# A change to a kernel

A Trainium2 kernel in Tile for eight cores. Each change is traced through the code before it is run; then its result is given, and at the end why.

## The inputs

From the reference program:

~~~python
D_MODEL = 1024
BATCH = 1
SEQ = 512
DEPTH = 1
FOX_HEADS = 8
FOX_HEAD_DIM = 64
FOX_WIDTH = FOX_HEADS * FOX_HEAD_DIM
FOX_Q_BLOCK = 128
MOBA_HEADS = 8
MOBA_HEAD_DIM = 64
MOBA_WIDTH = MOBA_HEADS * MOBA_HEAD_DIM
MOBA_BLOCK = 256
MOBA_TOPK = 3
MOBA_Q_CHUNK = 16
MLSTM_HEADS = 4
MLSTM_QK_DIM = 64
MLSTM_V_DIM = 128
MLSTM_QK_WIDTH = MLSTM_HEADS * MLSTM_QK_DIM
MLSTM_V_WIDTH = MLSTM_HEADS * MLSTM_V_DIM
MLSTM_CHUNK = 64
MLSTM_CONV = 4
N_BRANCHES = 3
BRANCH_WIDTH = 512
RMS_EPS = 1e-6
NEG = -1e30
SPLIT_SIZES = (
    FOX_WIDTH, FOX_WIDTH, FOX_WIDTH, FOX_WIDTH, FOX_HEADS,
    MOBA_WIDTH, MOBA_WIDTH, MOBA_WIDTH, MOBA_WIDTH,
    2 * MLSTM_QK_WIDTH, MLSTM_V_WIDTH, MLSTM_V_WIDTH, MLSTM_V_WIDTH,
    MLSTM_HEADS, MLSTM_HEADS,
    N_BRANCHES * D_MODEL,
)
IN_WIDTH = int(sum(SPLIT_SIZES))
SPLIT_POINTS = tuple(int(v) for v in np.cumsum(SPLIT_SIZES)[:-1])
kernel_name = "hybrid_fox_moba_mlstm_gated_parallel"
_drawn_inputs = setup_float32
def setup_float32(seed: int = 0) -> dict:
    key = jax.random.key(0)
    ks = jax.random.split(key, 12)
    f32 = jnp.float32
    x = jax.random.normal(ks[0], (BATCH, SEQ, D_MODEL), f32)
    norm_g = 1.0 + 0.02 * jax.random.normal(ks[1], (DEPTH, D_MODEL), f32)
    w_in = jax.random.normal(ks[2], (DEPTH, D_MODEL, IN_WIDTH), f32) * D_MODEL ** -0.5
    fox_b_f = (jnp.linspace(1.0, 4.0, FOX_HEADS, dtype=f32)[None, :]
               + 0.05 * jax.random.normal(ks[3], (DEPTH, FOX_HEADS), f32))
    mlstm_conv_w = jax.random.normal(ks[4], (DEPTH, MLSTM_CONV, 2 * MLSTM_QK_WIDTH), f32) * MLSTM_CONV ** -0.5
    mlstm_b_i = 0.1 * jax.random.normal(ks[5], (DEPTH, MLSTM_HEADS), f32)
    mlstm_b_f = (jnp.linspace(3.0, 6.0, MLSTM_HEADS, dtype=f32)[None, :]
                 + 0.05 * jax.random.normal(ks[6], (DEPTH, MLSTM_HEADS), f32))
    mlstm_head_g = 1.0 + 0.02 * jax.random.normal(ks[7], (DEPTH, MLSTM_V_WIDTH), f32)
    w_branch = jax.random.normal(ks[8], (DEPTH, N_BRANCHES, BRANCH_WIDTH, D_MODEL), f32) * BRANCH_WIDTH ** -0.5
    w_out = jax.random.normal(ks[9], (DEPTH, D_MODEL, D_MODEL), f32) * (0.5 * D_MODEL ** -0.5)
    final_norm_g = 1.0 + 0.02 * jax.random.normal(ks[10], (D_MODEL,), f32)
    return {"x": x, "norm_g": norm_g, "w_in": w_in, "fox_b_f": fox_b_f,
            "mlstm_conv_w": mlstm_conv_w, "mlstm_b_i": mlstm_b_i, "mlstm_b_f": mlstm_b_f,
            "mlstm_head_g": mlstm_head_g, "w_branch": w_branch, "w_out": w_out,
            "final_norm_g": final_norm_g}
def setup_float32(seed=0):
    import zlib
    import numpy as np
    out = dict(_drawn_inputs(seed))
    spreads = {}
    factors = {'norm_g': 7.118, 'mlstm_b_i': 8.0, 'mlstm_head_g': 8.0, 'final_norm_g': 2.92}
    for name, (base, spread) in spreads.items():
        noise = np.random.default_rng([zlib.crc32(name.encode()), seed]).standard_normal(out[name].shape)
        drawn = base * np.exp(spread * noise) if base else spread * noise
        out[name] = __import__('jax').numpy.asarray(drawn.astype(out[name].dtype))
    for name, factor in factors.items():
        out[name] = (out[name] * factor).astype(out[name].dtype)
    return out
def setup_inputs():
    return {k: jnp.asarray(v).astype(jnp.bfloat16) for k, v in setup_float32(0).items()}
~~~

## The kernel

This version passes the check below. Lines that stand in the diff are not repeated here, as marked.

~~~python
import numpy as np
import concourse.bass as bass
from concourse import mybir
from concourse.libnrt import PhysicalAddress, get_dma_mask_from_physical, logical_to_physical_core_id
ALU = mybir.AluOpType
AF = mybir.ActivationFunctionType
ET = mybir.EngineType
BF = mybir.dt.bfloat16
F32 = mybir.dt.float32
FH = mybir.dt.float16
AX = mybir.AxisListType
NEG = -1e30
GROUP = [list(range(8))]
OFF = dict(aq=0, ak=512, av=1024, az=1536, af=2048, bq=2056, bk=2568, bv=3080, bz=3592,
           cq=4104, ck=4360, cv=4616, co=5128, cz=5640, ci=6152, cf=6156, g=6160)
def input_shard_spec():
# ... lines 17 to 23 stand in the diff
        "mlstm_head_g": (None, e),
        "w_branch": (None, None, None, e),
    }
def _tables():
    rows = np.zeros((8, 512), np.float16)
    sel = np.zeros((8, 8), np.float32)
    k = np.arange(512, dtype=np.float32)
    for h in range(8):
        rows[h] = (2.0 ** -(h + 1.0)) * k
        sel[h, h // 2 * 2:h // 2 * 2 + 2] = 1.0
    return rows, sel
def kernel(tc, ins, outs):
    nc = tc.nc
    V, S, P, T, D = nc.vector, nc.scalar, nc.gpsimd, nc.tensor, nc.sync
    x = ins["x"][0]
    w = ins["w_in"][0]
    rows_np, sel_np = _tables()
    t_rows = nc.inline_tensor(rows_np, name="t_rows")
    t_sel = nc.inline_tensor(sel_np, name="t_sel")
    def after(inst, dep, sync=True):
        kind = mybir.DependencyClass.Sync if sync else mybir.DependencyClass.NoSync
        tc.add_manual_dep(inst.ins, dep.ins.name, mybir.DependencyInfo(kind, mybir.DependencyReason.DATA), reason="hold")
    with tc.sbuf_pool(name="sb", bufs=1) as pool, tc.psum_pool(name="ps", bufs=8) as pp, \
            tc.manual_schedule(engines={ET.PE, ET.Activation, ET.DVE, ET.SP}):
        def sb(shape, dt=BF, name=None):
            return pool.tile(shape, dt, name=name)
        def ps(shape=(128, 512), dt=F32):
            return pp.tile(list(shape), dt, name="ps", tag="ps")
        def allgather(out, src, stream):
            with tc.collective(replica_groups=GROUP, shared_outs=[out], sems=1, stream=stream) as cc:
                (recv,) = cc.sems
                send = cc.remote_dma_broadcast_einops(out, src, remote_sem=recv, repeat="R p f -> S p R f")
                cc.wait_inc(recv, send, acquire=[out])
            return send
        kF = sb([128, 512], FH, name="kF")
        qF = sb([128, 512], FH, name="qF")
        kM = sb([128, 512], FH, name="kM")
        qM = sb([128, 512], FH, name="qM")
        def gather(outs_, srcs, stream):
            with tc.collective(replica_groups=GROUP, shared_outs=outs_, sems=len(outs_), stream=stream) as cc:
                for arm in tc.SwitchCoreId([ET.Pool], n=128):
                    rank = arm.logical % 8
                    chip = arm.logical - rank
                    def addr(r):
                        return PhysicalAddress.from_phys(logical_to_physical_core_id(chip + r))
                    def route(r):
                        return get_dma_mask_from_physical(addr(r).phys, addr(0).phys)
                    to = addr(0)
                    for out, src, recv in zip(outs_, srcs, cc.sems):
                        cc.remote_dma(out[:, rank], src, remote_sem=recv, pid=to.pnc, routing_id=to.rid, dma_engine_mask=route(rank))
                    if rank == 0:
                        for out, recv in zip(outs_, cc.sems):
# ... lines 76 to 82 stand in the diff
        wv = sb([128, 8, 208], name="wv")
        S.preload_act_table_set("natural_log_exp_and_others")
        wrm = sb([128, 512], name="wrm")
        V.memset(wrm[:], 1.0)
        ones_f = sb([128, 128], F32, name="ones_f")
        V.memset(ones_f[:], 1.0)
        zero_f = sb([128, 128], F32, name="zero_f")
        V.memset(zero_f[:], 0.0)
        idf = sb([128, 128], F32, name="idf")
        tri = sb([128, 128], FH, name="tri")
        ones_h = sb([128, 128], FH, name="ones_h")
        V.memset(ones_h[:], 1.0)
        V.memset(kM[64:66, :], 0.0)
        V.memset(qM[64:66, :], 0.0)
        mask = sb([128, 128], name="mask")
        idb = sb([128, 128], name="idb")
        P.affine_select(idb[:], wrm[:, 0:128], [[1, 128]], ALU.is_equal, 0.0, base=0, channel_multiplier=-1)
        P.affine_select(idf[:], ones_f[:], [[1, 128]], ALU.is_equal, 0.0, base=0, channel_multiplier=-1)
        idh = sb([128, 128], FH, name="idh")
        P.affine_select(mask[:], zero_f[:], [[-1, 128]], ALU.is_ge, NEG, base=0, channel_multiplier=1)
        tri_i = P.affine_select(tri[:], ones_h[:], [[1, 128]], ALU.is_ge, 0.0, base=0, channel_multiplier=-1)
        brow = sb([128, 3], name="brow")
        for j, nm in enumerate(("fox_b_f", "mlstm_b_f", "mlstm_b_i")):
            after(P.dma_start(out=brow[:, j:j + 1], in_=ins[nm][:, :].broadcast_to([128, 1])), tri_i, False)
        ones_r = sb([1, 128], name="ones_r")
        mhalf = sb([128, 4], F32, name="mhalf")
        lnc = sb([128, 3], F32, name="lnc")
        def wload(dst, off, width):
            return D.dma_start(out=dst, in_=w[:, bass.ds(off, width)].rearrange("(k p) c -> p k c", p=128))
        wfl = sb([128, 16], name="wfl")
        wload(wv[:, :, 0:64], pid * 64 + OFF["av"], 64)
        fcols = w[bass.ds(pid * 128, 128), 1024:9232].rearrange("p (g c) -> p g c", g=2)[:, :, 1024:1032]
        D.dma_start(out=wfl[:].rearrange("p (g c) -> p g c", g=2), in_=fcols)
        for n, c in enumerate(("bv", "cv")):
            wload(wv[:, :, n * 64 + 64:n * 64 + 128], pid * 64 + OFF[c], 64)
        cw = sb([4, 128], name="cw")
        cwd = ins["mlstm_conv_w"][0]
        D.dma_start(out=cw[:].rearrange("t (g c) -> t g c", g=2), in_=cwd.rearrange("t (g c) -> t g c", g=2)[:, :, bass.ds(hp * 64, 64)])
        wc = sb([128, 8, 128], name="wc")
        w_hold = wload(wc[:, :, 0:64], hp * 64 + OFF["cq"], 64)
        wload(wc[:, :, 64:128], hp * 64 + OFF["ck"], 64)
        wq = sb([128, 8, 128], name="wq")
        wload(wq[:, :, 0:64], pid * 64 + OFF["aq"], 64)
        wload(wq[:, :, 64:128], pid * 64 + OFF["bq"], 64)
        wk = sb([128, 8, 128], name="wk")
        wload(wk[:, :, 0:64], pid * 64 + OFF["ak"], 64)
        wload(wk[:, :, 64:128], pid * 64 + OFF["bk"], 64)
        D.dma_start(out=kM[64:65, :], in_=t_rows[bass.ds(pid, 1), :])
        sel = sb([128, 8], F32, name="sel")
        D.dma_start(out=sel[:], in_=t_sel[bass.ds(pid, 1), :].broadcast_to([128, 8]))
        grow = sb([1, 64], name="grow")
        D.dma_start(out=grow[:], in_=ins["mlstm_head_g"][:, :])
        wz = sb([128, 8, 256], name="wz")
        for n, c in enumerate(("co", "az", "bz", "cz")):
            wload(wz[:, :, n * 64:(n + 1) * 64], pid * 64 + OFF[c], 64)
        wg = sb([128, 3, 8, 128], name="wg")
        for n in (2, 0, 1):
            wload(wg[:, n], pid * 128 + (OFF["g"] + n * 1024), 128)
        wbr = ins["w_branch"][0]
        wbc = sb([128, 8, 128], name="wbc")
        for h in range(2):
            D.dma_start(out=wbc[h * 64:(h + 1) * 64], in_=wbr[2].rearrange("(r p) d -> p r d", p=64))
        wba = sb([128, 8, 128], name="wba")
        for n in range(2):
            D.dma_start(out=wba[n * 64:(n + 1) * 64], in_=wbr[n].rearrange("(r p) d -> p r d", p=64))
        wo = sb([128, 8, 1024], name="wo")
        wor = ins["w_out"][0].rearrange("(r p) e -> p r e", p=128)
        for q in range(4):
            D.dma_start(out=wo[:, 2 * q:2 * q + 2], in_=wor[:, 2 * q:2 * q + 2])
# ... lines 152 to 158 stand in the diff
        va = sb([128, 4, 3, 65], name="va")
        warm = ps()
        for j in range(4):
            T.matmul(warm[:], wrm[:, 0:128], wrm[:], start=True, stop=True)
        gcol = sb([128, 8], F32, name="gcol")
        gcol_p = ps((128, 8), BF)
        ss1 = sb([64, 2], F32, name="ss1")
        jka = sb([64, 512], name="jka")
        jkb = sb([64, 512], name="jkb")
        x_p = ps((128, 8, 64), BF)
        T.transpose(gcol_p[:], gn8[:], idb[0:8, 0:8])
        for k in range(8):
            T.transpose(x_p[:, k], xs[:, k * 128:(k + 1) * 128], idb[0:64, 0:64])
        S.activation(jka[:], xs[:, 0:512], AF.Square, accum_out=ss1[:, 0:1])
        V.memset(lnc[:, 1:2], float(np.log(32.0)))
        V.tensor_tensor_reduce(jkb[:], xs[:, 512:1024], xs[:, 512:1024], 1.0, 1024e-6, ALU.mult, ALU.add, accum_out=ss1[:, 1:2])
        V.tensor_copy(gcol[:], gcol_p[:])
        ln1 = sb([64, 1], F32, name="ln1")
        rs1 = sb([64, 1], F32, name="rs1")
        S.activation(ln1[:], ss1[:, 0:1], AF.Ln, bias=ss1[:, 1:2])
        S.activation(rs1[:], ln1[:], AF.Exp, bias=lnc[0:64, 1:2], scale=-0.5)
        hT = [sb([128, 8, 4, 64], FH, name=f"hT{h}") for h in range(2)]
        colr = sb([64, 8, 1], F32, name="colr")
        allgather(wv[:, :, 192:208], wfl[:], "w")
        for h in range(2):
            hs = sb([128, 4, 64], FH, name=f"hs{h}")
            ev = V.tensor_tensor(hs[:], x_p[:, h * 4:h * 4 + 4], gcol[:, h * 4:h * 4 + 4].unsqueeze(2).broadcast_to([128, 4, 64]), ALU.mult)
            allgather(hT[h][:].rearrange("p r k t -> p r (k t)"), hs[:].rearrange("p k t -> p (k t)"), f"h{h}")
            if h == 0:
                allgather(colr[:], rs1[:], "r")
        V.tensor_copy(idh[:], idf[:])
        vpid = V.partition_id()
        vhp = V.snap(vpid // 2)
        idb2 = sb([128, 128], name="idb2")
        V.memset(ones_r[:], 1.0)
        V.memset(mhalf[:], -0.5)
        V.memset(lnc[:, 0:1], float(np.log(2.0)))
        V.memset(lnc[:, 2:3], 1024e-6)
        after(w_hold, ev)
        V.tensor_scalar(idb2[:], idf[:], 2.0, None, ALU.mult)
        V.memset(qF[64:66, :], 1.0)
        V.memset(qF[64:65, :], 64.0)
        V.memset(qM[64:65, :], 1.0)
        V.memset(cqs[:, 0:3], 0.0)
        V.memset(va[:, :, :, 64:65], 2.0)
        vall = [sb([64, 8, 256], name=f"vall{h}") for h in range(4)]
        pair4 = sb([128, 4, 32], F32, name="pair4")
        V.tensor_reduce(pair4[:, 0, :], idf[:].rearrange("p (q t) -> p t q", q=4), AX.X, ALU.add)
        for q in range(1, 4):
            V.tensor_copy(pair4[:, q, :], pair4[:, 0, :])
        def hk(k):
            return hS[k // 4][:, :, k % 4, :]
        def tok_mm(out, i, rhs, ks, stop):
            for k in ks:
                for e in range(2):
                    T.matmul(out[e * 64:(e + 1) * 64, :], hT[k // 4][:, 2 * i + e, k % 4, :], rhs[:, k, :], start=(k == 0),
                             stop=(stop and k == 7))
        warm2 = ps()
        for j in range(10):
            T.matmul(warm2[:], wrm[:, 0:128], wrm[:], start=True, stop=True)
        def v_mm(i, half):
            tok_mm(a_p[i], i, wv, range(half * 4, half * 4 + 4), True)
        def c_mm(q, wt, ks):
            for k in ks:
                T.matmul(q[:], wt[:, k, :], hk(k), start=(k == 0), stop=(k == 7))
        a_p = [ps((128, 208)) for i in range(4)]
        for i in range(4):
            v_mm(i, 0)
        dgr = sb([64, 8, 64], FH, name="dgr")
        V.tensor_tensor(dgr[:], idh[0:64, 0:64].unsqueeze(1).broadcast_to([64, 8, 64]), colr[:].broadcast_to([64, 8, 64]), ALU.mult)
        rcol = sb([128, 4], F32, name="rcol")
        rhalf = sb([128, 4], F32, name="rhalf")
        for z in range(2):
            V.tensor_copy(rcol[z * 64:(z + 1) * 64, :], colr[:].rearrange("p (i e) o -> p e (i o)", e=2)[:, z])
        r_p = ps((128, 8, 64))
        T.matmul(r_p[:], ones_h[0:64, :], dgr[:], start=True, stop=True)
        rrow = sb([128, 8, 64], FH, name="rrow")
        S.activation(rrow[:], r_p[:], AF.Copy)
        hS = [sb([128, 8, 4, 64], FH, name=f"hS{h}") for h in range(2)]
        for h in range(2):
            for z in range(2):
                (P if h and z else V).tensor_tensor(hS[h][:, :, 2 * z:2 * z + 2, :], hT[h][:, :, 2 * z:2 * z + 2, :],
                                                    rrow[:].unsqueeze(2).broadcast_to([128, 8, 2, 64]), ALU.mult)
        for i in range(4):
            v_mm(i, 1)
            S.activation(va[:, i, :, 0:64], a_p[i][:, 0:192].rearrange("p (n c) -> p n c", c=64), AF.Copy, scale=rcol[:, i:i + 1])
        V.tensor_scalar(rhalf[:], rcol[:], 0.5, None, ALU.mult)
        cq_p = ps()
        c_mm(cq_p, wc, range(4))
        cwc = sb([128, 4], F32, name="cwc")
        cw_p = ps((128, 4), BF)
        T.transpose(cw_p[:], cw[:], idb[0:4, 0:4])
        c_mm(cq_p, wc, range(4, 8))
        q_p = ps()
        c_mm(q_p, wq, range(4))
        fcol = sb([128, 3, 4], F32, name="fcol")
        f16 = sb([128, 16, 4], F32, name="f16")
        for i in range(4):
            V.tensor_scalar(f16[:, :, i], a_p[i][:, 192:208], rcol[:, i:i + 1], None, ALU.mult)
        for j, o in enumerate((vpid, vhp + 12, vhp + 8)):
            V.tensor_scalar(fcol[:, j:j + 1, :], f16[:, bass.ds(o, 1), :], brow[:, j:j + 1], None, ALU.add)
        fl = fcol[:, 0:2, :]
        nab = sb([128, 2, 4], F32, name="nab")
        V.scalar_tensor_tensor(nab[:], fl, -1.0, fl, ALU.mult, ALU.min)
        V.tensor_copy(cwc[:], cw_p[:])
        dg = sb([128, 4, 128], name="dg")
        for j in range(4):
            V.tensor_scalar(dg[:, j, :], idb[:], cwc[:, j:j + 1], None, ALU.mult)
        eab = sb([128, 2, 4], F32, name="eab")
        S.activation(eab[:], nab[:], AF.Exp)
        lab = sb([128, 2, 4], F32, name="lab")
        S.activation(lab[:], eab[:], AF.Ln, bias=1.0)
        lf = sb([128, 2, 4], F32, name="lf")
        V.scalar_tensor_tensor(lf[:], fl, 0.0, lab[:], ALU.min, ALU.subtract)
        lfh = sb([128, 2, 2, 4], FH, name="lfh")
        V.tensor_copy(lfh[:, 0], lf[:])
        V.tensor_tensor(lfh[:, 1], lf[:], lfh[:, 0], ALU.subtract)
        S.activation(cqs[:, 3:515], cq_p[:], AF.Copy)
        S.preload_act_table_set("exp_and_others")
        def proj(wt):
            q = ps()
            c_mm(q, wt, range(8))
            return q
        c_p = ps((128, 2, 4))
        for z in range(2):
            T.matmul(c_p[:], tri[:], lfh[:, z], start=(z == 0), stop=False)
            for j in range(1, 4):
                T.matmul(c_p[:, :, j:4], ones_h[:], lfh[:, z, :, 0:4 - j], start=False, stop=(z == 1 and j == 3))
        c_mm(q_p, wq, range(4, 8))
        C = sb([128, 2, 4], F32, name="C")
        V.tensor_copy(C[:], c_p[:])
        a_c = sb([128, 4], F32, name="a_c")
        V.tensor_tensor(a_c[:], fcol[:, 2, :], C[:, 1, :], ALU.subtract)
        ah = sb([128, 2, 4], FH, name="ah")
        V.tensor_copy(ah[:, 0], a_c[:])
        V.tensor_tensor(ah[:, 1], a_c[:], ah[:, 0], ALU.subtract)
        sp = sb([128, 4, 2], FH, name="sp")
        V.tensor_scalar(sp[:, :, 0], C[:, 0, :], -1.0 / 64, None, ALU.mult)
        hi64 = sb([128, 4], F32, name="hi64")
        V.tensor_scalar(hi64[:], sp[:, :, 0], 64.0, None, ALU.mult)
        V.scalar_tensor_tensor(sp[:, :, 1], C[:, 0, :], -1.0, hi64[:], ALU.mult, ALU.subtract)
        S.activation(qM[0:64, :], q_p[64:128, :], AF.Copy, scale=0.125)
        u_p = ps()
        for j in range(4):
            T.matmul(u_p[:], dg[:, j, :], cqs[:, j:j + 512], start=(j == 0), stop=(j == 3))
        ut = sb([128, 512], F32, name="ut")
        S.activation(ut[:], u_p[:], AF.Tanh, scale=0.5)
        V.tensor_scalar(qF[0:64, :], q_p[0:64, :], 0.125, None, ALU.mult)
        ab_p = ps()
        for j in range(4):
            for z in range(2):
                T.matmul(ab_p[:, j * 128:(j + 1) * 128], ah[:, z, j:j + 1].broadcast_to([128, 128]), idh[:], start=(z == 0),
                         stop=(z == 1))
        Mb = sb([128, 512], F32, name="Mb")
        V.tensor_tensor_scan(Mb[:], zero_f[:, 0:1].broadcast_to([128, 512]), ab_p[:], 0.0, ALU.add, ALU.max)
        sp_p = ps((2, 512))
        for j in range(4):
# ... lines 316 to 369 stand in the diff
            S.activation(thz[:, i, :], z_p[:], AF.Tanh, scale=rhalf[:, i:i + 1])
            S.activation(zc[:, i, :], z_p[:, 64:256], AF.Copy, scale=rcol[:, i:i + 1])
# ... lines 372 to 510 stand in the diff
                inc = cc.remote_dma_broadcast_einops(mr[:], mg[:].rearrange("p (s f) -> p s f", s=8), remote_sem=recv,
# ... lines 512 to 543 stand in the diff
            T.matmul(ss_p[:], pair4[:].rearrange("p q t -> p (q t)"), ss3[:], start=True, stop=True)
            ln3 = sb([128, 1], F32, name=f"ln3{h}")
            rs3 = sb([128, 1], F32, name=f"rs3{h}")
            S.activation(ln3[:], ss_p[:], AF.Ln, bias=lnc[:, 2:3])
            S.activation(rs3[:], ln3[:], AF.Exp, bias=lnc[:, 1:2], scale=-0.5)
            return rs3
        def out_scale(h, rs3):
# ... lines 551 to 563 stand in the diff
                for h in range(2):
                    for q in range(4):
                        (D if q % 2 == 0 else S).dma_start(out=ov[h][q], in_=vall[h * 2 + q // 2][q % 2 * 32:(q % 2 + 1) * 32])
~~~

## The check

Each version is built for the chip and then run in the instruction-level simulator with its race detector on. The run must end, and the outputs must be finite and agree with the reference within bounds. A version can fail by a data race, a semaphore race, a deadlock, NaN or inf, wrong values, a read of memory that it has not written, or a refusal by the build. The simulator fills memory that was never written with NaN and refuses most reads of bytes that still belong to an earlier tile. Tile gives a tile its slot at its first write; tiles of one tag take their slots in the order in which the code first writes them, while other ready work may be reordered; a deadlock over slots is found when the kernel is built.

## Change 1, to the kernel above

~~~diff
--- before.py
+++ after.py
@@ -17,7 +17,6 @@
     e = ("core_a", "core_b", "hbm")
     h = ("core_a", "core_b")
     return {
-        "x": (None, e, None),
         "fox_b_f": (None, e),
         "mlstm_b_i": (None, h),
         "mlstm_b_f": (None, h),
@@ -76,7 +75,9 @@
                             cc.wait_inc(recv, sum(route(r).bit_count() for r in range(8)), acquire=[out])
         xs = sb([64, 1024], name="xs")
         gn8 = sb([8, 128], name="gn8")
-        S.dma_start(out=xs[:], in_=x[:, :])
+        for arm in tc.SwitchCoreId([ET.Activation], n=128):
+            rank = arm.logical % 8
+            S.dma_start(out=xs[:], in_=x[rank * 64:(rank + 1) * 64, :])
         S.dma_start(out=gn8[:], in_=ins["norm_g"][0].rearrange("(k p) -> k p", p=128))
         pid = D.partition_id()
         hp = pid // 2
@@ -152,7 +153,8 @@
         xe = sb([128, 2, 256], name="xe")
         gfin = sb([128, 256], name="gfin")
         for q in range(4):
-            D.dma_start(out=xe[q * 32:(q + 1) * 32], in_=x[:, q * 256:(q + 1) * 256].rearrange("(h t) e -> t h e", h=2))
+            for h in range(2):
+                D.dma_start(out=xe[q * 32:(q + 1) * 32, h, :], in_=x[bass.ds(pid * 32 + h * 256, 32), q * 256:(q + 1) * 256])
             D.dma_start(out=gfin[q * 32:(q + 1) * 32],
                         in_=ins["final_norm_g"][q * 256:(q + 1) * 256].rearrange("(o e) -> o e", o=1).broadcast_to([32, 256]))
         cqs = sb([128, 515], name="cqs")
@@ -316,54 +318,56 @@
             T.matmul(sp_p[:, j * 128:(j + 1) * 128], sp[:, j, :], idh[:], start=True, stop=True)
         S.activation(kF[64:66, :], sp_p[:], AF.Copy)
         k_p = proj(wk)
-        Wm = [sb([128, 512 - j * 128], name=f"Wm{j}") for j in range(4)]
-        Mc = [sb([128, 128], F32, name=f"Mc{j}") for j in range(4)]
-        for j in range(4):
-            V.tensor_scalar(Mc[j][:], Mb[:, j * 128:(j + 1) * 128], a_c[:, j:j + 1], 0.0, ALU.subtract, ALU.max)
+        WmA = sb([128, 384], name="WmA")
+        WmB = sb([128, 896], name="WmB")
         qC = sb([64, 512], name="qC")
         kC = sb([64, 512], name="kC")
         V.scalar_tensor_tensor(qC[:], ut[0:64, :], 1.0, u_p[0:64, :], ALU.add, ALU.mult)
         V.scalar_tensor_tensor(kC[:], ut[64:128, :], 1.0, u_p[64:128, :], ALU.add, ALU.mult)
         Md = sb([128, 4, 128], F32, name="Md")
         mt = sb([128, 4], F32, name="mt")
+        def wm(t, c0, j, t0, t1, diag):
+            S.activation(t[:, c0:c0 + t1 - t0], Mb[:, t0:t1], AF.Exp, bias=a_c[:, j:j + 1], scale=-1.0)
+            if diag:
+                P.affine_select(t[:, c0:c0 + 128], t[:, c0:c0 + 128], [[1, 128]], ALU.is_ge, 0.0, base=0, channel_multiplier=-1)
+        wm(WmA, 0, 0, 0, 256, True)
+        wm(WmA, 256, 1, 128, 256, True)
         P.tensor_tensor(Md[:], Mb[:].rearrange("p (j t) -> p j t", j=4), idf[:].unsqueeze(1).broadcast_to([128, 4, 128]), ALU.mult)
         n = 64
         while n:
             P.tensor_tensor(Md[:, :, 0:n], Md[:, :, 0:n], Md[:, :, n:2 * n], ALU.add)
             n //= 2
         P.tensor_tensor(mt[:], Md[:, :, 0], C[:, 1, :], ALU.add)
-        for j in range(4):
-            S.activation(Wm[j][:, 0:128], Mc[j][:], AF.Exp, scale=-1.0)
-            P.affine_select(Wm[j][:, 0:128], Wm[j][:, 0:128], [[1, 128]], ALU.is_ge, 0.0, base=0, channel_multiplier=-1)
-            if j < 3:
-                S.activation(Wm[j][:, 128:], Mb[:, (j + 1) * 128:512], AF.Exp, bias=a_c[:, j:j + 1], scale=-1.0)
-            if j == 0:
-                S.activation(kM[0:64, :], k_p[64:128, :], AF.Copy)
+        S.activation(kM[0:64, :], k_p[64:128, :], AF.Copy)
         V.tensor_copy(kF[0:64, :], k_p[0:64, :])
+        negm = [sb([128, 4], F32, name=f"negm{n}") for n in range(2)]
         pE = [[sb([128, (i + 1) * 128], name=f"pE{n}{i}") for i in range(4)] for n in range(2)]
-        pT = [sb([128, 10, 128], name=f"pT{n}") for n in range(2)]
-        blk = (0, 1, 3, 6)
-        def score(n, qA, kA):
-            negm = sb([128, 4], F32, name=f"negm{n}")
-            for i in range(4):
-                s_p = ps((128, (i + 1) * 128))
-                T.matmul(s_p[:], qA[0:66, i * 128:(i + 1) * 128], kA[0:66, 0:(i + 1) * 128], start=True, stop=False)
-                T.matmul(s_p[:, i * 128:(i + 1) * 128], idb[:], mask[:], start=False, stop=True)
-                V.tensor_reduce(negm[:, i:i + 1], s_p[:], AX.X, ALU.max, negate=True)
-                S.activation(pE[n][i][:], s_p[:], AF.Exp, bias=negm[:, i:i + 1])
-        def turn(n, rows):
-            first, count = blk[rows[0]], sum(i + 1 for i in rows)
+        pT = [[sb([128, 3 + 4 * h, 128], name=f"pT{n}{h}") for h in range(2)] for n in range(2)]
+        qk = ((qF, kF), (qM, kM))
+        def score(n, i):
+            qA, kA = qk[n]
+            s_p = ps((128, (i + 1) * 128))
+            T.matmul(s_p[:], qA[0:66, i * 128:(i + 1) * 128], kA[0:66, 0:(i + 1) * 128], start=True, stop=False)
+            T.matmul(s_p[:, i * 128:(i + 1) * 128], idb[:], mask[:], start=False, stop=True)
+            V.tensor_reduce(negm[n][:, i:i + 1], s_p[:], AX.X, ALU.max, negate=True)
+            S.activation(pE[n][i][:], s_p[:], AF.Exp, bias=negm[n][:, i:i + 1])
+        def blk(h, i, j):
+            return (0, 1, 0, 3)[i] + j
+        def turn(n, h, eng):
+            count = 3 + 4 * h
             tp = ps((128, count, 128), BF)
-            for i in rows:
+            for i in (2 * h, 2 * h + 1):
                 for j in range(i + 1):
-                    T.transpose(tp[:, blk[i] - first + j, :], pE[n][i][:, j * 128:(j + 1) * 128], idb[:])
-            if count > 4:
-                S.activation(pT[n][:, first:first + count, :], tp[:], AF.Copy)
+                    T.transpose(tp[:, blk(h, i, j), :], pE[n][i][:, j * 128:(j + 1) * 128], idb[:])
+            if eng is S:
+                S.activation(pT[n][h][:], tp[:], AF.Copy)
             else:
-                V.tensor_copy(pT[n][:, first:first + count, :], tp[:])
+                V.tensor_copy(pT[n][h][:], tp[:])
         thz = sb([128, 4, 256], F32, name="thz")
         sz = sb([128, 4, 3, 64], name="sz")
         zc = sb([128, 4, 192], name="zc")
+        th1 = sb([128, 4, 64], F32, name="th1")
+        gb = sb([128, 64], name="gb")
         def zo(i):
             z_p = ps((128, 256))
             tok_mm(z_p, i, wz, range(8), True)
@@ -372,139 +376,175 @@
             szi = sz[:, i].rearrange("p n c -> p (n c)")
             P.tensor_tensor(szi, thz[:, i, 64:256], zc[:, i, :], ALU.mult)
             P.tensor_tensor(szi, szi, zc[:, i, :], ALU.add)
+            S.activation(th1[:, i], thz[:, i, 0:64], AF.Copy, bias=1.0)
+        def szg(h):
+            hs_ = slice(2 * h, 2 * h + 2)
+            P.tensor_tensor(sz[:, hs_, 2, :], sz[:, hs_, 2, :], gb[:].unsqueeze(1).broadcast_to([128, 2, 64]), ALU.mult)
+        GWA = sb([128, 384], name="GWA")
+        GWB = sb([128, 896], name="GWB")
+        em2 = sb([128, 4], F32, name="em2")
+        hc = [sb([128, 2, 64], F32, name=f"hc{h}") for h in range(2)]
+        ssa = [sb([128, 8, 2], F32, name=f"ssa{h}") for h in range(2)]
+        ssm = [sb([128, 2], F32, name=f"ssm{h}") for h in range(2)]
+        yab = [sb([128, 2, 2, 64], name=f"yab{h}") for h in range(2)]
+        yabT = [sb([128, 256], name=f"yabT{h}") for h in range(2)]
+        yab_all = [sb([128, 8, 256], name=f"yab_all{h}") for h in range(2)]
+        ycT = [sb([128, 128], name=f"ycT{h}") for h in range(2)]
+        yc_all = [sb([128, 8, 128], name=f"yc_all{h}") for h in range(2)]
+        gt = sb([128, 3, 2, 256], name="gt")
+        def qk_c(dst, wt, parts):
+            c0 = parts[0][3]
+            g_p = ps((128, sum(t1 - t0 for _, t0, t1, _ in parts)))
+            for j, t0, t1, c in parts:
+                T.matmul(g_p[:, c - c0:c - c0 + t1 - t0], kC[:, j * 128:(j + 1) * 128], qC[:, t0:t1], start=True, stop=True)
+            n = g_p.shape[-1]
+            V.scalar_tensor_tensor(dst[:, c0:c0 + n], g_p[:], 1.0 / 32, wt[:, c0:c0 + n], ALU.mult, ALU.mult)
+        def gw(j, i):
+            if i < 2:
+                return GWA[:, (j + i) * 128:(j + i + 1) * 128]
+            c = 768 if j == 3 else j * 256 + (i - 2) * 128
+            return GWB[:, c:c + 128]
+        def read_c(h):
+            o_p = ps((128, 2, 65))
+            for ii in range(2):
+                i = 2 * h + ii
+                for j in range(i + 1):
+                    T.matmul(o_p[:, ii, :], gw(j, i), va[:, j, 2, :], start=(j == 0), stop=(j == i))
+            return o_p
+        def norm_c(h, o_p):
+            dn = sb([128, 2], F32, name=f"dn{h}")
+            ss2 = sb([128, 2], F32, name=f"ss2{h}")
+            hsq = sb([128, 64], name=f"hsq{h}")
+            V.scalar_tensor_tensor(dn[:], o_p[:, :, 64], -1.0, em2[:, 2 * h:2 * h + 2], ALU.mult, ALU.max)
+            V.tensor_tensor(dn[:], o_p[:, :, 64], dn[:], ALU.max)
+            V.reciprocal(dn[:], dn[:])
+            for ii in range(2):
+                V.scalar_tensor_tensor(hc[h][:, ii], o_p[:, ii, 0:64], dn[:, ii:ii + 1], th1[:, 2 * h + ii], ALU.mult, ALU.mult)
+            for ii in range(2):
+                S.activation(hsq[:], hc[h][:, ii], AF.Square, accum_out=ss2[:, ii:ii + 1])
+            allgather(ssa[h][:], ss2[:], f"s{h}")
+        def pv(n, h):
+            oo = ps((128, 2, 65))
+            for ii in range(2):
+                i = 2 * h + ii
+                for j in range(i + 1):
+                    T.matmul(oo[:, ii, :], pT[n][h][:, blk(h, i, j), :], va[:, j, n, :], start=(j == 0), stop=(j == i))
+            return oo
+        def norm_ab(h, oo):
+            yn = sb([128, 2, 64], name=f"yn{h}")
+            rc = [sb([128, 2], F32, name=f"rc{h}{n}") for n in range(2)]
+            for n in (1, 0):
+                V.reciprocal(rc[n][:], oo[n][:, :, 64])
+            for ii in range(2):
+                S.activation(yn[:, ii], oo[1][:, ii, 0:64], AF.Copy, scale=rc[1][:, ii:ii + 1])
+            for ii in range(2):
+                V.scalar_tensor_tensor(yab[h][:, ii, 0, :], oo[0][:, ii, 0:64], rc[0][:, ii:ii + 1], sz[:, 2 * h + ii, 0, :], ALU.mult, ALU.mult)
+            V.tensor_tensor(yab[h][:, :, 1, :], yn[:], sz[:, 2 * h:2 * h + 2, 1, :], ALU.mult)
+        def send_ab(h):
+            yp = ps((128, 256), BF)
+            for ii in range(2):
+                T.transpose(yp[:, ii * 128:(ii + 1) * 128], yab[h][:, ii].rearrange("p n c -> p (n c)"), idb[:])
+            V.tensor_copy(yabT[h][:], yp[:])
+            allgather(yab_all[h][:], yabT[h][:], f"y{h}")
+        def stat_c(h):
+            ssx = sb([128, 2, 8], F32, name=f"ssx{h}")
+            V.tensor_tensor(ssx[:], ssa[h][:].rearrange("p r f -> p f r"), sel[:].unsqueeze(1).broadcast_to([128, 2, 8]), ALU.mult)
+            V.tensor_reduce(ssm[h][:], ssx[:], AX.X, ALU.add)
+            V.tensor_scalar(ssm[h][:], ssm[h][:], 4.0 / 128, 4e-6, ALU.mult, ALU.add)
+            P.tensor_tensor(ssm[h][:], ssm[h][:], mhalf[:, 0:2], ALU.pow)
+        def gate_c(h):
+            yc = sb([128, 2, 64], name=f"yc{h}")
+            for ii in range(2):
+                V.scalar_tensor_tensor(yc[:, ii], hc[h][:, ii], ssm[h][:, ii:ii + 1], sz[:, 2 * h + ii, 2, :], ALU.mult, ALU.mult)
+            return yc
+        def send_c(h, yc):
+            ycp = ps((128, 128), BF)
+            T.transpose(ycp[:], yc[:].rearrange("p i c -> p (i c)"), idb[:])
+            V.tensor_copy(ycT[h][:], ycp[:])
+            allgather(yc_all[h][:], ycT[h][:], f"yc{h}")
+        def gates(n, h):
+            gp = ps((128, 256))
+            for k in range(8):
+                T.matmul(gp[:], wg[:, n, k, :], hS[k // 4][:, 4 * h:4 * h + 4, k % 4, :], start=(k == 0), stop=(k == 7))
+            S.activation(gt[:, n, h, :], gp[:], AF.Tanh, scale=0.5)
         zo(0)
-        score(1, qM, kM)
-        score(0, qF, kF)
+        for i in range(2):
+            score(1, i)
+        for i in range(2):
+            score(0, i)
+        qk_c(GWA, WmA, ((0, 0, 256, 0), (1, 128, 256, 256)))
+        wm(WmB, 0, 0, 256, 512, False)
+        wm(WmB, 256, 1, 256, 512, False)
         zo(1)
-        GW = sb([128, 4, 512], name="GW")
-        for j in range(4):
-            g_p = ps((128, 512 - j * 128))
-            T.matmul(g_p[:], kC[:, j * 128:(j + 1) * 128], qC[:, j * 128:512], start=True, stop=True)
-            V.scalar_tensor_tensor(GW[:, j, j * 128:512], g_p[:], 1.0 / 32, Wm[j][:], ALU.mult, ALU.mult)
-        for rows in ((0, 1, 2), (3,)):
-            turn(1, rows)
-        em2 = sb([128, 4], F32, name="em2")
+        wm(WmB, 512, 2, 256, 512, True)
+        wm(WmB, 768, 3, 384, 512, True)
         S.activation(em2[:], mt[:], AF.Exp, bias=lnc[:, 0:1], scale=-1.0)
-        th1 = sb([128, 4, 64], F32, name="th1")
-        gb = sb([128, 64], name="gb")
+        score(1, 2)
+        score(1, 3)
+        turn(1, 0, S)
+        score(0, 2)
+        turn(0, 0, S)
+        score(0, 3)
         gr_p = ps((128, 64))
         T.matmul(gr_p[:], ones_r[:], grow[:], start=True, stop=True)
+        zo(2)
         S.activation(gb[:], gr_p[:], AF.Copy)
-        zo(2)
-        S.activation(th1[:, 0:3], thz[:, 0:3, 0:64], AF.Copy, bias=1.0)
+        szg(0)
+        oo = [None, None]
+        for n in (1, 0):
+            oo[n] = pv(n, 0)
+        o_p = read_c(0)
+        norm_c(0, o_p)
+        norm_ab(0, oo)
+        qk_c(GWB, WmB, ((0, 256, 512, 0), (1, 256, 512, 256)))
+        qk_c(GWB, WmB, ((2, 256, 512, 512), (3, 384, 512, 768)))
         zo(3)
-        S.activation(th1[:, 3], thz[:, 3, 0:64], AF.Copy, bias=1.0)
-        o_p = ps((128, 4, 65))
-        for i in range(4):
-            for j in range(i + 1):
-                T.matmul(o_p[:, i, :], GW[:, j, i * 128:(i + 1) * 128], va[:, j, 2, :], start=(j == 0), stop=(j == i))
-        P.tensor_tensor(sz[:, :, 2, :], sz[:, :, 2, :], gb[:].unsqueeze(1).broadcast_to([128, 4, 64]), ALU.mult)
-        dn = sb([128, 4], F32, name="dn")
-        V.scalar_tensor_tensor(dn[:], o_p[:, :, 64], -1.0, em2[:], ALU.mult, ALU.max)
-        V.tensor_tensor(dn[:], o_p[:, :, 64], dn[:], ALU.max)
-        V.reciprocal(dn[:], dn[:])
-        hc = sb([128, 4, 64], F32, name="hc")
-        ss2 = sb([128, 4], F32, name="ss2")
-        hsq = sb([128, 64], name="hsq")
-        for i in range(4):
-            V.scalar_tensor_tensor(hc[:, i], o_p[:, i, 0:64], dn[:, i:i + 1], th1[:, i], ALU.mult, ALU.mult)
-        for rows in ((0, 1, 2), (3,)):
-            turn(0, rows)
-        for i in range(4):
-            S.activation(hsq[:], hc[:, i], AF.Square, accum_out=ss2[:, i:i + 1])
-        ssa = sb([128, 8, 4], F32, name="ssa")
-        allgather(ssa[:], ss2[:], "s")
-        gt = sb([128, 3, 2, 8, 32], name="gt")
-        gp = {}
-        def gates_a(n):
-            gp[n] = ps()
-            for k in range(4):
-                T.matmul(gp[n][:], wg[:, n, k, :], hk(k), start=(k == 0), stop=False)
-        def gates_b(n):
-            for k in range(4, 8):
-                T.matmul(gp[n][:], wg[:, n, k, :], hk(k), start=False, stop=(k == 7))
-            S.activation(gt[:, n], gp[n][:].rearrange("p (b h t) -> p h b t", h=2, t=32), AF.Tanh, scale=0.5)
-        yab = sb([128, 4, 2, 64], name="yab")
-        yabT = [sb([128, 256], name=f"yabT{h}") for h in range(2)]
-        yab_all = [sb([128, 8, 256], name=f"yab_all{h}") for h in range(2)]
-        yc = sb([128, 2, 2, 64], name="yc")
-        ycT = sb([128, 256], name="ycT")
-        yc_all = sb([128, 8, 256], name="yc_all")
-        def pv(n):
-            oo = ps((128, 4, 65))
-            for i in range(4):
-                for j in range(i + 1):
-                    T.matmul(oo[:, i, :], pT[n][:, blk[i] + j, :], va[:, j, n, :], start=(j == 0), stop=(j == i))
-            rc = sb([128, 4], F32, name=f"rc{n}")
-            V.reciprocal(rc[:], oo[:, :, 64])
-            if n:
-                yn = sb([128, 4, 64], name="yn")
-                for i in range(4):
-                    S.activation(yn[:, i], oo[:, i, 0:64], AF.Copy, scale=rc[:, i:i + 1])
-                return yn
-            for i in range(4):
-                V.scalar_tensor_tensor(yab[:, i, n, :], oo[:, i, 0:64], rc[:, i:i + 1], sz[:, i, n, :], ALU.mult, ALU.mult)
-        gates_a(2)
-        yn = pv(1)
-        pv(0)
-        gates_b(2)
-        V.tensor_tensor(yab[:, :, 1, :], yn[:], sz[:, :, 1, :], ALU.mult)
-        gates_a(0)
-        ssm = sb([128, 4], F32, name="ssm")
-        ssx = sb([128, 4, 8], F32, name="ssx")
-        V.tensor_tensor(ssx[:], ssa[:].rearrange("p r f -> p f r"), sel[:].unsqueeze(1).broadcast_to([128, 4, 8]), ALU.mult)
-        V.tensor_reduce(ssm[:], ssx[:], AX.X, ALU.add)
-        V.tensor_scalar(ssm[:], ssm[:], 4.0 / 128, 4e-6, ALU.mult, ALU.add)
-        P.tensor_tensor(ssm[:], ssm[:], mhalf[:], ALU.pow)
-        yp = ps((128, 512), BF)
-        for i in range(4):
-            T.transpose(yp[:, i * 128:(i + 1) * 128], yab[:, i].rearrange("p n c -> p (n c)"), idb[:])
-        def send_yab(h):
-            V.tensor_copy(yabT[h][:].rearrange("p (b t) -> p b t", t=32), yp[:].rearrange("p (b h t) -> p h b t", h=2, t=32)[:, h])
-            allgather(yab_all[h][:], yabT[h][:], f"y{h}")
-        send_yab(0)
-        send_yab(1)
-        for i in range(4):
-            V.scalar_tensor_tensor(yc[:, i % 2, i // 2, :], hc[:, i], ssm[:, i:i + 1], sz[:, i, 2, :], ALU.mult, ALU.mult)
-        gates_b(0)
-        gates_a(1)
-        ycp = ps((128, 256), BF)
-        for ii in range(2):
-            T.transpose(ycp[:, ii * 128:(ii + 1) * 128], yc[:, ii].rearrange("p q c -> p (q c)"), idb[:])
-        V.tensor_copy(ycT[:].rearrange("p (h b t) -> p h b t", h=2, t=32), ycp[:].rearrange("p (b h t) -> p h b t", h=2, t=32))
-        allgather(yc_all[:], ycT[:], "yc")
-        gates_b(1)
-        S.preload_act_table_set("natural_log_exp_and_others")
+        szg(1)
+        send_ab(0)
+        turn(1, 1, S)
+        turn(0, 1, V)
+        stat_c(0)
+        gates(2, 0)
+        for n in (1, 0):
+            oo[n] = pv(n, 1)
+        o_p = read_c(1)
+        norm_c(1, o_p)
+        norm_ab(1, oo)
+        yc0 = gate_c(0)
+        gates(0, 0)
+        send_c(0, yc0)
+        send_ab(1)
+        stat_c(1)
+        gates(1, 0)
+        yc1 = gate_c(1)
+        gates(2, 1)
+        send_c(1, yc1)
         mrec = {}
-        def branch_ab(h, mc=None):
-            bb = [ps((128, 256)) for n in range(2)]
+        def branch_ab(h, z):
+            bb = [ps((128, 128)) for n in range(2)]
             for r in range(8):
                 for n in range(2):
                     hs_ = slice(n * 64, (n + 1) * 64)
-                    T.matmul(bb[n][:], wba[hs_, r, :], yab_all[h][hs_, r, :], start=(r == 0), stop=(r == 7))
-            tt = [sb([128, 256], F32, name=f"tt{h}{n}") for n in range(2)]
+                    T.matmul(bb[n][:], wba[hs_, r, :], yab_all[h][hs_, r, z * 128:(z + 1) * 128], start=(r == 0), stop=(r == 7))
+            tt = [sb([128, 128], F32, name=f"tt{h}{z}{n}") for n in range(2)]
             for n in range(2):
-                V.scalar_tensor_tensor(tt[n][:], gt[:, n, h].rearrange("p b t -> p (b t)"), 1.0, bb[n][:], ALU.add, ALU.mult)
-            if mc is not None:
-                V.tensor_tensor(mc[:], mc[:], tt[0][:].rearrange("p (q t) -> p q t", q=2), ALU.add)
-            if mc is not None:
-                return tt[1]
-            P.tensor_tensor(tt[0][:], tt[0][:], tt[1][:], ALU.add)
+                V.scalar_tensor_tensor(tt[n][:], gt[:, n, h, z * 128:(z + 1) * 128], 1.0, bb[n][:], ALU.add, ALU.mult)
+            V.tensor_tensor(tt[0][:], tt[0][:], tt[1][:], ALU.add)
             return tt[0]
         def branch_c(h):
             bc = [ps((128, 128)) for q in range(2)]
             for r in range(8):
                 for q in range(2):
                     hs_ = slice(q * 64, (q + 1) * 64)
-                    T.matmul(bc[q][:], wbc[hs_, r, :], yc_all[hs_, r, h * 128:(h + 1) * 128], start=(r == 0), stop=(r == 7))
+                    T.matmul(bc[q][:], wbc[hs_, r, :], yc_all[h][hs_, r, :], start=(r == 0), stop=(r == 7))
             mc = sb([128, 2, 128], F32, name=f"mc{h}")
             for q in range(2):
-                V.scalar_tensor_tensor(mc[:, q, :], gt[:, 2, h, q * 4:(q + 1) * 4, :].rearrange("p b t -> p (b t)"), 1.0,
-                                       bc[q][:], ALU.add, ALU.mult)
+                V.scalar_tensor_tensor(mc[:, q, :], gt[:, 2, h, q * 128:(q + 1) * 128], 1.0, bc[q][:], ALU.add, ALU.mult)
             return mc
-        def merge(h, tsum, mc):
+        def merge(h, ts, mc):
             mg = sb([128, 256], name=f"mg{h}")
-            V.tensor_tensor(mg[:], tsum[:], mc[:].rearrange("p q t -> p (q t)"), ALU.add)
+            for z in range(2):
+                V.tensor_tensor(mg[:, z * 128:(z + 1) * 128], ts[z][:], mc[:, z, :], ALU.add)
             mr = sb([128, 8, 32], name=f"mrec{h}")
             with tc.collective(replica_groups=GROUP, shared_outs=[mr[:]], sems=1, stream=f"m{h}") as cc:
                 (recv,) = cc.sems
@@ -512,32 +552,29 @@
                                                      rearrange="R P S F -> S P R F")
                 cc.wait_inc(recv, inc, acquire=[mr[:]])
             mrec[h] = mr
-        ts0 = branch_ab(0)
-        ts1 = branch_ab(1)
-        mc0 = branch_c(0)
-        merge(0, ts0, mc0)
-        mc1 = branch_c(1)
-        merge(1, ts1, mc1)
-        warm3 = ps()
-        for j in range(3):
-            T.matmul(warm3[:], wrm[:, 0:128], wrm[:], start=True, stop=True)
-        ov = outs[0][0].rearrange("(r h t) (q e) -> h q t r e", h=2, t=32, q=4)
+        def branches(h):
+            ts = [branch_ab(h, z) for z in range(2)]
+            merge(h, ts, branch_c(h))
+        branches(0)
+        gates(0, 1)
+        gates(1, 1)
+        S.preload_act_table_set("natural_log_exp_and_others")
+        branches(1)
+        ov = outs[0][0].rearrange("(h r t) (q e) -> h q t r e", h=2, t=32, q=4)
         fos = [ps((128, 256)) for h in range(2)]
         for h in range(2):
             T.matmul(fos[h][:], idb2[:], xe[:, h, :], start=True, stop=False)
-        def out_mm(h, rs):
-            fo = fos[h]
-            for r in rs:
+        def out_mm(h):
+            for r in range(8):
                 for q in range(4):
-                    T.matmul(fo[q * 32:(q + 1) * 32, :], mrec[h][:, r, :], wo[:, r, q * 256:(q + 1) * 256], start=False,
+                    T.matmul(fos[h][q * 32:(q + 1) * 32, :], mrec[h][:, r, :], wo[:, r, q * 256:(q + 1) * 256], start=False,
                              stop=(r == 7), tile_position=(0, q * 32))
-            return fo
         vg = [sb([128, 256], name=f"vg{h}") for h in range(2)]
-        def out_res(h, fo):
+        def out_res(h):
             vsq = sb([128, 256], name=f"vsq{h}")
             ss3 = sb([128, 1], F32, name=f"ss3{h}")
-            S.activation(vsq[:], fo[:], AF.Square, scale=0.5, accum_out=ss3[:])
-            V.scalar_tensor_tensor(vg[h][:], fo[:], 0.5, gfin[:], ALU.mult, ALU.mult)
+            S.activation(vsq[:], fos[h][:], AF.Square, scale=0.5, accum_out=ss3[:])
+            V.scalar_tensor_tensor(vg[h][:], fos[h][:], 0.5, gfin[:], ALU.mult, ALU.mult)
             return ss3
         def out_norm(h, ss3):
             ss_p = ps((128, 1))
@@ -551,13 +588,15 @@
             vo = sb([128, 256], name=f"vo{h}")
             V.tensor_scalar(vo[:], vg[h][:], rs3[:], None, ALU.mult)
             gather([vall[h * 2 + c][:] for c in range(2)], [vo[c * 64:(c + 1) * 64] for c in range(2)], f"v{h}")
-        fo0 = out_mm(0, range(8))
-        s0 = out_res(0, fo0)
-        fo1 = out_mm(1, range(5))
+        out_mm(0)
+        s0 = out_res(0)
+        warm3 = ps()
+        for j in range(3):
+            T.matmul(warm3[:], wrm[:, 0:128], wrm[:], start=True, stop=True)
         r0 = out_norm(0, s0)
-        out_mm(1, range(5, 8))
         out_scale(0, r0)
-        s1 = out_res(1, fo1)
+        out_mm(1)
+        s1 = out_res(1)
         out_scale(1, out_norm(1, s1))
         for arm in tc.SwitchCoreId([ET.SP, ET.Activation], n=128):
             if arm.logical % 8 == 0:
~~~

### Trace

1. The diff, hunk by hunk.
- Spec: `"x"` loses its shard entry, so x is indexed as 512 full rows.
- `xs` is loaded through `tc.SwitchCoreId([ET.Activation], n=128)`, rows `rank * 64`.
- `xe` is loaded by eight copies at rows `pid * 32 + h * 256`.
- `Wm[j]`/`Mc[j]` become packed `WmA` [128,384] and `WmB` [128,896]. The clamp `V.tensor_scalar(Mc[j]..., ALU.subtract, ALU.max)` goes.
- `score` is split by row block i, and `turn`, `pv`, `read_c`, `norm_c`, `norm_ab`, `send_ab`, `stat_c`, `gate_c`, `send_c` and `gates` are split by sequence half h. `pT`, `hc`, `ssa`, `yab`, `yc_all` and `gt` are reshaped, with streams `s0`, `s1`, `yc0`, `yc1`.
- `branch_ab` works per 128 columns, `merge` takes two pieces, and the output view becomes `(h r t)`.
- The tail reorders `out_mm`, `warm3` and `out_norm`.

2. Token order. Is the new half-major order consistent? `gates(n, h)` reads ranks `4 * h:4 * h + 4`, 64 tokens each, so 256h to 256h+255. `yab[h][:, ii]` holds block i = 2h+ii, transposed into columns ii*128, which are the same tokens. `merge` splits 256 columns as `(s f)` with s=8, so core s receives tokens 256h+32s to 256h+32s+31. `xe[:, h]` loads x from `pid * 32 + h * 256`, and `ov` uses `(h r t)`. All agree.

3. x rows. The switch arm loads `x[rank * 64:(rank + 1) * 64, :]`: rank 0 rows 0–63, rank 3 rows 192–255, rank 7 rows 448–511. Shape [64,1024] equals `xs`. The transposes of `xs` read bytes written there. Bounds for `xe`: 7*32+256+32 = 512, the last row exactly. How the spec treats an absent name lies outside the printed lines.

4. Packed indices. `qk_c(GWA, ...)`: j=0 has columns 0–255, j=1 columns 256–383. `gw(0,0)`=0, `gw(0,1)`=128, `gw(1,1)`=256. For GWB: j=0 at 0, j=1 at 256, j=2 at 512 with tokens 256–511, j=3 at 768 with tokens 384–511. `gw(2,3)` = 2*256+128 = 640 and `gw(3,3)` = 768. The second `qk_c` call has c0=512 and width 256+128=384, filling 512–895. `blk`: h=0 gives 0, 1, 2; h=1 gives 0–2 and 3–6. Every position read is written.

5. PSUM sizes and groups. The largest transpose tile is 7*128*2 = 1792 bytes, inside 2 KiB; `o_p` and `oo` are 520 bytes. In `read_c` two groups share a bank, but ii=0 ends before ii=1 starts. The Trainium skill's PSUM page states that the first matmul flag clears the bits and not the data, so the finished first group survives. `fos[h]` is started over all 128 partitions by `idb2` and then accumulates with `start=False`.

6. Slots, eight in tag `ps`. Could PE wait for a slot whose reader needs later PE work? At the first reads `oo[1]`, `oo[0]`, `o_p` are held. Their readers in `norm_c(0)` and `norm_ab(0)` need `em2`, written earlier from `mt`, and `th1[:, 0:2]` and `sz` blocks 0 and 1, from earlier `zo(0)`, `zo(1)`. In the middle, `qk_c(GWB, ...)` needs WmB, made by ScalarE and Pool from `Mb`. At the end `fos` holds two, and `ss_p` and `warm3` take two. `branches(0)` uses gates (0,0), (1,0), (2,0), already evaluated; `branches(1)` uses (2,1), (0,1), (1,1), written before it. No cycle shows.

7. Cross-core order. `stat_c(0)` waits for `ssa[0]`, sent in `norm_c(0)` earlier on every core. `branches(0)` waits for `yab_all[0]` and `yc_all[0]`, whose sends precede it. Each collective has its own stream and output; no receive buffer is reused.

8. Operands. `V.scalar_tensor_tensor(hc...)` has one PSUM tensor (`o_p`), with `dn` and `th1` in SBUF. `tt` reads one PSUM `bb`. Pool operands `szi`, `Md`, `ssm`, `gb` are SBUF. `szg(0)` follows the write of `gb`; `szg(1)` follows `zo(3)`.

9. The lost clamp. Before, the diagonal block computed max(M_t - a_s, 0) and then exp of its negative, so no value exceeded 1. Now `wm` does `S.activation(t[...], Mb[:, t0:t1], AF.Exp, bias=a_c[:, j:j + 1], scale=-1.0)`, which is exp(a_s - M_t). For t ≥ s the running maximum holds a_s, so the exponent is at most about 0. For t < s it does not. How large can a_s - M_t be?

10. Sizes from the inputs. `norm_g` is scaled by 7.118, h has spread about 7.1, and `w_in` has spread 1/32 over 1024 rows, so gate preactivations have spread about 7.1. The forget bias lies between 3 and 6. With bias 3 the mean of min(z,0) is about -1.6, and with bias 6 about -0.8; `lab` takes off slightly more. `a_c` = input gate - C, and C is the running sum of lf. Over 128 tokens a rises by roughly 100 (bias 6) to 200 (bias 3). `Mb` starts at 0 and follows a, so at t near 0 and s near 127 the exponent is 100 to 200.

11. Finding. fp32 exp overflows above about 88.7, and bf16 has about the same range. `wm(WmA, 0, 0, 0, 256, True)` therefore writes +inf into the part with t < s, on at least the cores of the lower-bias heads. The same holds in the diagonal blocks of j=1, 2 and 3.

12. Does the next line erase it? `P.affine_select(t[...], ..., ALU.is_ge, 0.0, ...)` writes 0.0 where t < s. If it is a true select, the later `GWA` product sees only finite weights and the outputs stay finite. The inf still exists as the result of an instruction and is read by Pool. Correction to step 11: the fault is an inf on the way rather than necessarily in the output. The Trainium skill does not say how the select treats a discarded inf. Elsewhere the code masks with finite `NEG`, and it previously bounded this very exponent.

13. Weighing. Layout, indices, banks, slots and collective order closed. The one fault is inf in the `WmA`/`WmB` diagonal blocks, certain on every schedule with these inputs. Whether it counts depends on intermediate values being held to finiteness. The forecast is that it is met as inf on the way; the alternative is a pass through the select.

Verdict before the run: it produces NaN or inf (chance of passing: 38 in 100).

### Result

The version produced NaN or inf.

~~~text
concourse.bass_interp.WorkerFailure: Worker process crashed during simulation: 1 (exit code 1), 2 (exit code 1), 3 (exit code 1), 4 (exit code 1), 5 (exit code 1), 7 (exit code 1), 8 (exit code 1)
Worker 1 raised bass_rust.NonfiniteError: dt.float32@Mb_593_set:[[512, 128], [1, 256]]_acted has 2653 nonfinite elements, 8.0963134765625%
(The other workers' errors are in this exception's `raised`, and on stderr.)
~~~

## Trying a fix

Step 11. The `[[512, 128], [1, 256]]` read of `Mb` in the message is `wm(WmA, 0, 0, 0, 256, True)`; 2653 of its 128 * 256 = 32768 results are nonfinite. All four diagonal blocks need `Mc` clamped before `AF.Exp`; the packed `WmA` and `WmB` can stay.

~~~diff
--- before.py
+++ after.py
@@ -321,4 +321,7 @@
         WmA = sb([128, 384], name="WmA")
         WmB = sb([128, 896], name="WmB")
+        Mc = [sb([128, 128], F32, name=f"Mc{j}") for j in range(4)]
+        for j in range(4):
+            V.tensor_scalar(Mc[j][:], Mb[:, j * 128:(j + 1) * 128], a_c[:, j:j + 1], 0.0, ALU.subtract, ALU.max)
         qC = sb([64, 512], name="qC")
         kC = sb([64, 512], name="kC")
@@ -328,6 +331,9 @@
         mt = sb([128, 4], F32, name="mt")
         def wm(t, c0, j, t0, t1, diag):
-            S.activation(t[:, c0:c0 + t1 - t0], Mb[:, t0:t1], AF.Exp, bias=a_c[:, j:j + 1], scale=-1.0)
+            d = 128 if diag else 0
+            if t1 - t0 > d:
+                S.activation(t[:, c0 + d:c0 + t1 - t0], Mb[:, t0 + d:t1], AF.Exp, bias=a_c[:, j:j + 1], scale=-1.0)
             if diag:
+                S.activation(t[:, c0:c0 + 128], Mc[j][:], AF.Exp, scale=-1.0)
                 P.affine_select(t[:, c0:c0 + 128], t[:, c0:c0 + 128], [[1, 128]], ALU.is_ge, 0.0, base=0, channel_multiplier=-1)
         wm(WmA, 0, 0, 0, 256, True)
~~~

Each diagonal block now takes the exponential of a value at most 0, and the columns beyond it have t > s, where the running maximum holds the exponent near or below 0. Every packed column is still written once. `Mc` adds 2 KiB of SBUF per partition and no PSUM tile, so slot order is unchanged. The remaining risk is a fault later in the reordered halves or the tail, which the early stop hid. Chance of passing: 82 in 100.

The patched version passed the check.

The pass confirms that the clamp removes the inf and that the rest of change 1 holds, though not on a chip, where the patched version was not run. It cures the fault and gives up part of the change: the removal of the separate clamp, and the single exponential over a diagonal block with its neighbour. "Every packed column is still written once" is false: `P.affine_select` rewrites each diagonal block. A masked copy of each diagonal block of `Mb`, made before `AF.Exp`, is another place. `Mb` itself cannot have all its diagonal blocks masked in place ahead of the exponentials: its columns 128 to 255 hold the diagonal block of j=1, and `wm(WmA, 0, 0, 0, 256, True)` reads the same columns unmasked for j=0.

## Why change 1 failed

The deciding rule comes from the message: a non-finite result of `S.activation` is refused, though the following `P.affine_select(..., ALU.is_ge, 0.0, ...)` would replace it. Before the change, `ALU.subtract, ALU.max` against 0.0 kept every diagonal exponent at or below 0.

On a chip only the checker objects: the excess lies only where t < s, and the select puts 0.0 there before `qk_c` multiplies (not run).

The trace in hindsight. Step 9 decided it by comparing the removed clamp with the new `AF.Exp` line. Steps 10 and 11 hold for the block in the message, j=0: mean log gates near -1.6 and -0.8 give about 205 and 102 over 128 tokens, both above 88.7. The printed message quotes one worker and this first read only, so the inf in the blocks of j=1, 2 and 3 rests on the same estimate and was not shown.

Step 13's doubt, whether an inf that the select erases counts, is settled by the message: it does. Step 12 left open how the select treats a discarded inf; the failing run stopped before showing that, and the patched version gives the select no inf. Step 3 rested on the unprinted handling of a name absent from the spec; the pass shows that the absence is accepted. No second fault showed.

To carry over. When a causal mask is moved from before an exponential to after it, or a clamp on its argument is dropped, bound the exponent over the masked half too, because this checker refuses an inf from that exponential that the next instruction would overwrite.
